# A change to a kernel

A Trainium2 kernel in raw Bass. Each change is traced through the code before it is run; then its result is given, and at the end why.

## The inputs

From the reference program:

~~~python
D_MODEL = 1024
BATCH = 1
SEQ = 512
DEPTH = 2
DEC_BATCH = 8
DEC_SEQ = 4
PAST_LEN = 512
PAGE_SIZE = 128
N_MIXERS = 2
N_CONV_LAYERS = (DEPTH + 1) // 2
N_SB_LAYERS = DEPTH // 2
CONV_WIDTH = 31
N_HEADS = 16
HEAD_DIM = D_MODEL // N_HEADS
Q_BLOCK = 128
N_GROUPS = 4
EXPERTS_PER_GROUP = 8
N_EXPERTS = N_GROUPS * EXPERTS_PER_GROUP
TOP_K_FINE = 2
D_EXPERT = D_MODEL // 4
NORM_EPS = 1e-6
LN_EPS = 1e-5
SB_BIAS_INIT = -6.0
kernel_name = "hybrid_conformer_conv_stickbreaking_hmoe_step"
_drawn_inputs = setup_inputs
def setup_inputs(seed: int = 0) -> dict:
    key = jax.random.key(seed)
    ks = jax.random.split(key, 32)
    f32 = jnp.float32
    def nrm(k, shape, scale):
        return jax.random.normal(k, shape, f32) * scale
    n_pages = PAST_LEN // PAGE_SIZE
    n_used = DEC_BATCH * n_pages
    n_pool = n_used + n_used // 4
    perm = jax.random.permutation(ks[5], n_pool)
    page_table = perm[:n_used].reshape(DEC_BATCH, n_pages).astype(jnp.int32)
    D = D_MODEL
    return {
        "x_prompt": nrm(ks[0], (BATCH, SEQ, D), 1.0),
        "x_sample": nrm(ks[1], (DEC_BATCH, DEC_SEQ, D), 1.0),
        "state_conv": nrm(ks[2], (N_CONV_LAYERS, DEC_BATCH, CONV_WIDTH - 1, D), 1.0),
        "cache_k": nrm(ks[3], (N_SB_LAYERS, n_pool, PAGE_SIZE, N_HEADS, HEAD_DIM), 1.0),
        "cache_v": nrm(ks[4], (N_SB_LAYERS, n_pool, PAGE_SIZE, N_HEADS, HEAD_DIM), 1.0),
        "page_table": page_table,
        "norm_mix": 1.0 + nrm(ks[6], (DEPTH, D), 0.05),
        "norm_ffn": 1.0 + nrm(ks[7], (DEPTH, D), 0.05),
        "norm_final": 1.0 + nrm(ks[8], (D,), 0.05),
        "conv_w_pw1": nrm(ks[9], (N_CONV_LAYERS, D, 2 * D), D ** -0.5),
        "conv_b_pw1": nrm(ks[10], (N_CONV_LAYERS, 2 * D), 0.02),
        "conv_w_dw": nrm(ks[11], (N_CONV_LAYERS, CONV_WIDTH, D), CONV_WIDTH ** -0.5),
        "conv_b_dw": nrm(ks[12], (N_CONV_LAYERS, D), 0.02),
        "conv_ln_g": 1.0 + nrm(ks[13], (N_CONV_LAYERS, D), 0.05),
        "conv_ln_b": nrm(ks[14], (N_CONV_LAYERS, D), 0.02),
        "conv_w_pw2": nrm(ks[15], (N_CONV_LAYERS, D, D), D ** -0.5),
        "conv_b_pw2": nrm(ks[16], (N_CONV_LAYERS, D), 0.02),
        "sb_w_qkv": nrm(ks[17], (N_SB_LAYERS, D, 3 * D), D ** -0.5),
        "sb_w_o": nrm(ks[18], (N_SB_LAYERS, D, D), D ** -0.5),
        "sb_logit_bias": SB_BIAS_INIT + nrm(ks[26], (N_SB_LAYERS, N_HEADS), 0.1),
        "moe_w_coarse": nrm(ks[19], (DEPTH, D, N_GROUPS), D ** -0.5),
        "moe_b_coarse": nrm(ks[20], (DEPTH, N_GROUPS), 0.01),
        "moe_w_fine": nrm(ks[21], (DEPTH, N_GROUPS, D, EXPERTS_PER_GROUP), D ** -0.5),
        "moe_b_fine": nrm(ks[22], (DEPTH, N_GROUPS, EXPERTS_PER_GROUP), 0.01),
        "moe_w_gate": nrm(ks[23], (DEPTH, N_EXPERTS, D, D_EXPERT), D ** -0.5),
        "moe_w_up": nrm(ks[24], (DEPTH, N_EXPERTS, D, D_EXPERT), D ** -0.5),
        "moe_w_down": nrm(ks[25], (DEPTH, N_EXPERTS, D_EXPERT, D), D_EXPERT ** -0.5),
    }
def setup_inputs(seed=0):
    import zlib
    import numpy as np
    out = dict(_drawn_inputs(seed))
    spreads = {}
    factors = {'sb_logit_bias': 31.688,
     'moe_b_coarse': 4.832,
     'moe_b_fine': 3.698,
     'cache_k': 8.0,
     'cache_v': 8.0,
     'sb_w_o': 8.0}
    for name, (base, spread) in spreads.items():
        noise = np.random.default_rng([zlib.crc32(name.encode()), seed]).standard_normal(out[name].shape)
        drawn = base * np.exp(spread * noise) if base else spread * noise
        out[name] = __import__('jax').numpy.asarray(drawn.astype(out[name].dtype))
    for name, factor in factors.items():
        out[name] = (out[name] * factor).astype(out[name].dtype)
    return out
~~~

## The kernel

This version passes the check below. Parts that the changes do not touch are left out, as marked.

~~~python
import concourse.bass as bass
from concourse import mybir
import numpy as np
from contextlib import ExitStack
F32 = mybir.dt.float32
BF16 = mybir.dt.bfloat16
I32 = mybir.dt.int32
U32 = mybir.dt.uint32
ALU = mybir.AluOpType
ACT = mybir.ActivationFunctionType
AX = mybir.AxisListType
P = 128
D = 1024
KT = D // P
SEQ = 512
DB, DS = 8, 4
NS = DB * DS
TOK = SEQ + NS
NB = SEQ // P + 1
ROWS = [P] * (SEQ // P) + [NS]
# ... lines 21 to 24 left out
STREAM = HIST + SEQ + DB * (HIST + DS)
SAMPLE0 = HIST + SEQ
NH, DH = 16, 64
PAST, PAGE = 512, 128
NPG = PAST // PAGE
NG, EPG = 4, 8
NE = NG * EPG
# ... lines 32 to 34 left out
CAP = 64
# ... lines 36 to 44 left out
A_RING = A_XS + KT * XCOLS + 256
# ... lines 46 to 51 left out
assert A_PICK + NB * PIECE <= A_XS
# ... lines 53 to 59 left out
class LoopChain:
    def __init__(self, eng, sem, it, per):
        self.eng, self.sem, self.it, self.per, self.n = eng, sem, it, per, 0
    def __call__(self, ins):
        self.n += 1
        assert self.n <= self.per
        ins.then_inc(self.sem, 1)
        self.eng.wait_ge(self.sem, self.it * self.per + self.n)
class Kernel:
    def __init__(self, nc, ctx, dram):
# ... lines 70 to 72 left out
        self.X = self.sb("X", [P, NB, D])
        self.arena = self.sb("arena", [P, A_END])
        self.ident = self.sb("ident", [P, P])
        self.before = self.sb("before", [P, P])
        self.negtri = self.sb("negtri", [P, P])
        self.ones = self.sb("ones", [P, P])
        self.negones = self.sb("negones", [P, P])
        self.count = self.sb("count", [P, PIECE])
        self.iota = self.count[:, 0:NE]
        self.valid = self.sb("valid", [P, NB])
        self.vec = self.sb("vec", [P, KT, NV])
        self.wr = self.sb("wr", [P, 2, KT, NR])
        self.br = self.sb("br", [P, 2, NR])
        self.ss = self.sb("ss", [P, NB])
        self.rstd = self.sb("rstd", [P, NB])
        self.wts = self.sb("wts", [P, NB, 2])
        self.pos = self.sb("pos", [P, NB, 2], I32)
        self.posf = self.sb("posf", [P, len(PIECES), NB, 2])
        self.start = self.sb("start", [P, NE + 2], I32)
        self.early = self.sb("early", [P, RING], I32)
        self.starts = self.sb("starts", [P, NE * NPASS], I32)
        self.over = self.sb("over", [P, 1], I32)
        self.psum = ctx.enter_context(nc.psum_tensor("psum", [P, 8 * 512], F32))
        self.ps = [self.psum[:, 512 * i:512 * i + 512] for i in range(8)]
        self.ys_dram = nc.dram_tensor("slots_out", [XCOLS, D], F32, kind="Internal").ap()
    def sb(self, name, shape, dt=F32):
        return self.ctx.enter_context(self.nc.sbuf_tensor(name, shape, dt))
# ... lines 100 to 108 left out
    def region(self, at, *dims):
# ... lines 110 to 112 left out
        assert at + n <= A_END
# ... lines 114 to 128 left out
def square_sums(K, act, sem, per_block, scratch):
    for b, r in enumerate(ROWS):
        if per_block:
            act.wait_ge(sem, per_block * (b + 1))
        K.nc.scalar.activation(scratch[b][0:r], K.X[0:r, b, :], ACT.Square, accum_out=K.ss[0:r, b:b + 1])
def stage_setup(K):
    nc, d = K.nc, K.d
    s_vec, s_x, s_c, s_t, s_v = (K.sem(f"setup_{n}") for n in ("vec", "x", "const", "turn", "out"))
    s_pool, s_br = K.sem("setup_pool"), K.sem("setup_br")
    rows = K.region(A_RING, D)
    with nc.Block() as block:
        @block.sync
        def _(sp):
            sp.dma_start(rows[V_DW:V_DW + W], d["conv_w_dw"][0]).then_inc(s_vec, 16)
            sp.dma_start(rows[V_MIX:V_MIX + 2], d["norm_mix"]).then_inc(s_vec, 16)
            sp.dma_start(rows[V_FFN:V_FFN + 2], d["norm_ffn"]).then_inc(s_vec, 16)
            sp.dma_start(rows[V_B1:V_B1 + 2], d["conv_b_pw1"].rearrange("a (h c) -> (a h) c", h=2)).then_inc(s_vec, 16)
            for r, n in ((V_BDW, "conv_b_dw"), (V_LNG, "conv_ln_g"), (V_LNB, "conv_ln_b")):
                sp.dma_start(rows[r:r + 1], d[n]).then_inc(s_vec, 16)
            sp.dma_start(K.X[:, 0:4, :], d["x_prompt"][0].rearrange("(b p) c -> p b c", p=P)).then_inc(s_x, 16)
            sp.dma_start(K.X[0:NS, 4, :], d["x_sample"].rearrange("s t c -> (s t) c")).then_inc(s_x, 16)
# ... lines 150 to 164 left out
        def _(pool):
# ... lines 166 to 172 left out
            nc.gpsimd.affine_select(out=K.ident[:], in_=K.ident[:], compare_op=ALU.not_equal, fill=1.0, base=0,
                                    pattern=[[-1, P]], channel_multiplier=1).then_inc(s_c, 1)
            nc.gpsimd.affine_select(out=K.before[:], in_=K.before[:], compare_op=ALU.is_ge, fill=1.0, base=0,
                                    pattern=[[-1, P]], channel_multiplier=1)
            nc.gpsimd.affine_select(out=K.negtri[:], in_=K.negtri[:], compare_op=ALU.is_gt, fill=-1.0, base=0,
                                    pattern=[[1, P]], channel_multiplier=-1)
            nc.gpsimd.affine_select(out=K.valid[:], in_=K.valid[:], compare_op=ALU.is_gt, fill=0.0,
                                    base=NS + P * (NB - 1), pattern=[[-P, NB]], channel_multiplier=-1)
            nc.gpsimd.iota(K.count[:], pattern=[[1, PIECE]], base=0, channel_multiplier=0,
                           allow_small_or_imprecise_dtypes=True)
        @block.vector
        def _(dve):
            nc.vector.memset(K.ss[:], 1.0).then_inc(s_v, 1)
            for k in range(KT):
                dve.wait_ge(s_t, k + 1)
                nc.vector.tensor_copy(K.vec[:, k, :], K.ps[k][:, 0:NV])
        @block.tensor
        def _(pe):
            pe.wait_ge(s_c, 1)
            pe.wait_ge(s_vec, 7 * 16)
            for k in range(KT):
                nc.tensor.transpose(K.ps[k][:, 0:NV], rows[0:NV, k * P:(k + 1) * P], K.ident[0:NV, 0:NV]).then_inc(s_t, 1)
def stage_norm(K, tag, gain_row):
# ... lines 196 to 199 left out
    small = K.ps[7][:, 0:KT * NS].rearrange("p (k t) -> p k t", k=KT)
    with nc.Block() as block:
        @block.scalar
        def _(act):
# ... lines 204 to 206 left out
            for b in (1, 3):
                nc.scalar.activation(HN[:, b, :], K.X[:, b, :], ACT.Copy, scale=K.rstd[:, b:b + 1]).then_inc(s_hn, 1)
            for k in range(1, KT, 2):
                act.wait_ge(s_t, k + 1)
                nc.scalar.activation(HT[:, k, 0:SEQ], K.ps[k % 6][:], ACT.Copy, scale=K.vec[:, k, gain_row:gain_row + 1]).then_inc(s_e, 1)
        @block.vector
        def _(dve):
            nc.vector.tensor_scalar(K.ss[:], K.ss[:], 1.0 / D, NORM_EPS, ALU.mult, ALU.add).then_inc(s_ms, 1)
# ... lines 215 to 217 left out
            for b in (0, 2, 4):
                r = ROWS[b]
                nc.vector.tensor_scalar(HN[0:r, b, :], K.X[0:r, b, :], K.rstd[0:r, b:b + 1], None, ALU.mult).then_inc(s_hn, 1)
            for k in range(0, KT, 2):
                dve.wait_ge(s_t, k + 1)
                nc.vector.tensor_scalar(HT[:, k, 0:SEQ], K.ps[k % 6][:], K.vec[:, k, gain_row:gain_row + 1], None, ALU.mult).then_inc(s_e, 1)
            dve.wait_ge(s_t, KT)
            nc.vector.tensor_tensor(HT[:, :, SEQ:TOK], small, K.vec[:, :, gain_row:gain_row + 1].to_broadcast([P, KT, NS]), ALU.mult)
        @block.tensor
        def _(pe):
            pe.wait_ge(s_hn, NB)
            for k in range(KT):
                if k >= 6:
                    pe.wait_ge(s_e, KT - 2)
                cols = slice(k * P, (k + 1) * P)
                nc.tensor.transpose(small[:, k, :], HN[0:NS, NB - 1, cols], K.ident[0:NS, 0:NS])
                for b in range(4):
                    last = nc.tensor.transpose(K.ps[k % 6][:, b * P:(b + 1) * P], HN[:, b, cols], K.ident[:])
                last.then_inc(s_t, 1)
def stage_conv_in(K):
# ... lines 238 to 244 left out
    at = A_XS
# ... lines 246 to 251 left out
    fresh = K.region(at, KT, NS); at += KT * NS
# ... lines 253 to 256 left out
    sprod = K.region(hn, DB, DS, W); hn += DB * DS * W
    sred = [K.region(hn + i * NS, DB, DS, 1) for i in range(2)]; hn += 2 * NS
    assert hn <= A_HT and POOLT % 3 == 0
    K.C = C
    K.w2 = K.region(at, KT, D); at += KT * D
    K.conv_end = at
    K.s_w2 = K.sem("conv_w_pw2")
    wsrc = d["conv_w_pw1"][0].rearrange("(k p) (h c m) -> c p k h m", p=P, h=2, m=P)
    NHR = DB // 2 * HIST
# ... lines 266 to 268 left out
    def samples(ct, lo, n):
        return U[:, ct, SAMPLE0:STREAM].rearrange("p (s t) -> p s t", t=HIST + DS)[:, :, lo:lo + n]
    with nc.Block() as block:
        @block.sync
        def _(sp):
            sp.dma_start(hist[0:NHR], d["state_conv"][0].rearrange("(a s) t c -> (s t) a c", a=2)).then_inc(s["hist"], 16)
            sp.dma_start(d["conv_state_s"][0, :, 0:HIST - DS, :], d["state_conv"][0, :, DS:HIST, :]).then_inc(s_st, 16)
# ... lines 276 to 284 left out
            for q in range(DB):
                sp.dma_start(d["conv_state_s"][0, q, HIST - DS:HIST, :], tail[DS * q:DS * (q + 1), 1, :]).then_inc(s_out, 16)
            sp.wait_ge(s_out, 16 * (1 + DB))
        @block.gpsimd
        def _(pool):
            nc.gpsimd.memset(U[:, :, 0:HIST], 0.0).then_inc(s["zero"], 1)
            pool.sem_inc(s["added"], POOLT - 1)
            with pool.Fori(0, loops) as it:
                for u in range(2):
# ... lines 294 to 297 left out
                    win = bass.AP(win.tensor, win.offset, [win.ap[0], [HIST + DS, DB], [1, DS], [1, W]])
                    taps = K.vec[:, bass.ds(ct, 1), V_DW:V_DW + W].unsqueeze(1).to_broadcast([P, DB, DS, W])
                    nc.gpsimd.tensor_tensor(sprod, win, taps, ALU.mult).then_inc(s["sprod"], 1)
# ... lines 301 to 306 left out
            for k in range(KT):
                last = nc.gpsimd.tensor_copy(fresh[:, k, :].rearrange("p (s t) -> p s t", t=DS), samples(k, HIST, DS))
            last.then_inc(s["zero"], 1)
        @block.tensor
        def _(pe):
# ... lines 312 to 331 left out
            for k in range(KT):
                nc.tensor.transpose(K.ps[k // 4][0:HIST, k % 4 * P:(k % 4 + 1) * P], stream(k, SEQ, SEQ + HIST), K.ident[:])
                last = nc.tensor.transpose(K.ps[2 + k // 4][0:NS, k % 4 * P:(k % 4 + 1) * P], fresh[:, k, :], K.ident[:])
            last.then_inc(s_tr, 1)
        @block.scalar
        def _(act):
            def sigmoid(ct, u):
# ... lines 339 to 341 left out
                for n in range(2):
                    last = nc.scalar.activation(sg[u][:, n * HALF:(n + 1) * HALF], K.ps[4 * u + 2 + n][:, 0:HALF],
                                                ACT.Sigmoid, bias=K.vec[:, ct, V_B1 + 1:V_B1 + 2])
                last.then_inc(s["sig"], 1)
            def body(it):
                for u in range(2):
                    ct = 2 * it + u
                    act.wait_ge(s["glu"], ct + 3)
                    for n in range(POOLT):
# ... lines 351 to 354 left out
                        nc.scalar.activation(prods[n % 3], stream(ct, n, n + SEQ), ACT.Copy, scale=K.vec[:, ct, V_DW + n:V_DW + n + 1]).then_inc(s["prod"], 1)
# ... lines 356 to 360 left out
            for q in range(4):
                r = HIST if q < 2 else NS
                nc.scalar.activation(tail[0:r, q // 2, q % 2 * 512:(q % 2 + 1) * 512], K.ps[q][0:r, :], ACT.Copy).then_inc(s_ev, 1)
        @block.vector
        def _(dve):
# ... lines 366 to 378 left out
            def body(it):
                for u in range(2):
                    ct = 2 * it + u
                    dve.wait_ge(s["sig"], ct + 1)
                    ba = K.vec[:, ct, V_B1:V_B1 + 1]
                    nc.vector.scalar_tensor_tensor(out=stream(ct, HIST, HIST + HALF), in0=K.ps[4 * u][:, 0:HALF], scalar=ba,
                                                   in1=sg[u][:, 0:HALF], op0=ALU.add, op1=ALU.mult)
                    nc.vector.scalar_tensor_tensor(out=stream(ct, HIST + HALF, HIST + SEQ), in0=K.ps[4 * u + 1][:, 0:SEQ - HALF], scalar=ba,
                                                   in1=sg[u][:, HALF:SEQ], op0=ALU.add, op1=ALU.mult)
                    nc.vector.scalar_tensor_tensor(
                        out=samples(ct, HIST, DS), in0=K.ps[4 * u + 1][:, SEQ - HALF:HALF].rearrange("p (s t) -> p s t", t=DS), scalar=ba,
                        in1=sg[u][:, SEQ:TOK].rearrange("p (s t) -> p s t", t=DS), op0=ALU.add, op1=ALU.mult).then_inc(s["gchain"], 1)
# ... lines 391 to 394 left out
                    bd = K.vec[:, ct, V_BDW:V_BDW + 1]
                    c = C[:, ct, 0:SEQ]
                    for n, j in enumerate(range(POOLT, W)):
                        wj, x = K.vec[:, ct, V_DW + j:V_DW + j + 1], stream(ct, j, j + SEQ)
                        if n >= 2:
                            dve.wait_ge(s["tap"], taps * ct + n - 1)
                        if n == 0:
                            last = nc.vector.tensor_scalar(c, x, wj, bd, ALU.mult, ALU.add)
                        elif n == 1:
                            last = nc.vector.tensor_scalar(C2, x, wj, None, ALU.mult)
                        else:
                            y = C2 if n % 2 else c
                            last = nc.vector.scalar_tensor_tensor(out=y, in0=x, scalar=wj, in1=y, op0=ALU.mult, op1=ALU.add)
# ... lines 408 to 414 left out
                    nc.vector.tensor_reduce(sred[u], sprod, AX.X, ALU.add).then_inc(s["sred"], 1)
# ... lines 416 to 421 left out
def stage_conv_out(K):
# ... lines 423 to 426 left out
    at = K.conv_end
    sq = K.region(at, KT, TOK); at += KT * TOK
    mean, rstd = K.region(A_HT, TOK), K.region(A_HT + TOK, TOK)
    halves = [slice(0, HALF), slice(HALF, TOK)]
    with nc.Block() as block:
# ... lines 432 to 435 left out
        def _(pool):
# ... lines 437 to 439 left out
            for b, r in enumerate(ROWS):
                last = nc.gpsimd.tensor_tensor(K.X[0:r, b, :], K.X[0:r, b, :], b2[0:r], ALU.add)
# ... lines 442 to 466 left out
        def _(act):
# ... lines 468 to 472 left out
            for k in range(KT):
                act.wait_ge(s["scaled"], k + 1)
                nc.scalar.activation(C[:, k, :], C[:, k, :], ACT.Silu, bias=K.vec[:, k, V_LNB:V_LNB + 1],
                                     scale=K.vec[:, k, V_LNG:V_LNG + 1]).then_inc(s["act"], 1)
            square_sums(K, act, s["added"], 2, [K.region(A_HT + 2 * TOK, D)] + [K.region(A_HN + D * b, D) for b in range(1, NB)])
        @block.vector
        def _(dve):
            dve.wait_ge(s["sum"], 1)
            for h in range(2):
                last = nc.vector.tensor_scalar(mean[:, halves[h]], K.ps[h][:, 0:HALF], 1.0 / D, None, ALU.mult)
# ... lines 483 to 487 left out
            for h in range(2):
                last = nc.vector.tensor_scalar(rstd[:, halves[h]], K.ps[2 + h][:, 0:HALF], 1.0 / D, LN_EPS, ALU.mult, ALU.add)
# ... lines 490 to 493 left out
            for k in range(KT):
                dve.wait_ge(s["square"], k + 1)
                nc.vector.tensor_tensor(C[:, k, :], C[:, k, :], rstd, ALU.mult).then_inc(s["scaled"], 1)
            dve.wait_ge(s["bias"], 1)
            for b, r in enumerate(ROWS):
                for n in range(2):
                    g = 2 * b + n
                    dve.wait_ge(s["y"], g + 1)
                    x = K.X[0:r, b, n * 512:(n + 1) * 512]
# ... lines 503 to 508 left out
def late_places(K):
    dims = ((NB, NG + 1), (NB, 1), (NB, 1), (NB, 1), (NE,), (NE + 2,), (1,), (RING,))
    at, views = A_RING - 256, []
# ... lines 512 to 514 left out
    assert at <= A_RING
    return views
def first_slots(K, do):
# ... lines 518 to 520 left out
    do(v.tensor_scalar(early, K.iota[:, 0:RING], float(CAP), None, ALU.mult))
    do(v.tensor_tensor(early, early, st[:, 0:RING], ALU.min))
    return v.tensor_copy(K.early[:], early)
def late_results(K, do):
    v = K.nc.vector
    ex, esum, gtop, w1, cnt, st, mx, _ = late_places(K)
    do(v.tensor_reduce(esum, ex[:, :, 0:NG], AX.X, ALU.add))
# ... lines 528 to 530 left out
    do(v.tensor_tensor(K.wts[:, :, 0:1], gtop, w1, ALU.mult))
    do(v.tensor_tensor(K.wts[:, :, 1:2], K.wts[:, :, 0:1], ex[:, :, NG:NG + 1], ALU.mult))
    for c in range(NPASS):
        v.tensor_scalar(K.starts[:].rearrange("p (e c) -> p e c", c=NPASS)[:, :, c], st[:, 0:NE], float(c * CAP), float(SLOTS), ALU.add, ALU.min)
    do(v.tensor_reduce(mx, cnt, AX.X, ALU.max))
    do(v.tensor_scalar(mx, mx, float(CAP), None, ALU.is_gt))
    do(v.tensor_copy(K.over[:], mx))
def stage_route(K, layer):
    nc = K.nc
    K.s_win = [K.sem(f"moe{layer}_win{w}") for w in range(2)]
    K.s_wdown = [K.sem(f"moe{layer}_wdown{w}") for w in range(2)]
# ... lines 542 to 546 left out
    at = [A_XS]
# ... lines 548 to 562 left out
    ex, _, _, _, cnt, st, _, _ = late_places(K)
    REST = tmp(NB, D)
    first = K.region16(at[0], NB, D); tmp(NB * D // 2)
    before, ones = (tmp(P // 2).bitcast(BF16) for _ in range(2))
    mm = tmp(NB, NE // 2)
    mm = K.region16(at[0] - NB * NE // 2, NB, NE)
# ... lines 569 to 571 left out
    with nc.Block() as block:
        @block.tensor
        def _(pe):
# ... lines 575 to 580 left out
            for b in range(NB):
                for b2 in range(b + 1):
                    nc.tensor.matmul(ranks[:, b, :], before if b2 == b else ones, mm[:, b2, :], start=(b2 == 0), stop=(b2 == b))
            for b in range(NB):
                last = nc.tensor.matmul(counts, ones, mm[:, b, :], start=(b == 0), stop=(b == NB - 1))
# ... lines 586 to 618 left out
        def _(dve):
# ... lines 620 to 627 left out
            v.tensor_tensor(lg[:, 0:NB - 1, :], logits[:, 0:NB - 1, :], br.unsqueeze(1).to_broadcast([P, NB - 1, NR]), ALU.add)
            do(v.tensor_tensor(lg[0:NS, NB - 1, :], logits[0:NS, NB - 1, :], br[0:NS], ALU.add))
# ... lines 630 to 637 left out
            do(v.tensor_tensor(og, K.iota[:, 0:NG].unsqueeze(1).to_broadcast([P, NB, NG]), gi.to_broadcast([P, NB, NG]), ALU.is_equal))
            for g in range(NG):
                last = v.tensor_tensor(prod[:, :, g, :], lg[:, :, NG + EPG * g:NG + EPG * (g + 1)],
                                       og[:, :, g:g + 1].to_broadcast([P, NB, EPG]), ALU.mult)
            do(last)
            do(v.tensor_reduce(f8, prod.rearrange("p b g e -> p b e g"), AX.X, ALU.add))
# ... lines 644 to 649 left out
            for j, e in ((0, e1), (1, e2)):
                do(v.tensor_copy(fidx, fi[:, :, j:j + 1]))
                do(v.scalar_tensor_tensor(out=e, in0=gi, scalar=float(EPG), in1=fidx, op0=ALU.mult, op1=ALU.add))
            for m, e in ((m1, e1), (m2, e2)):
                do(v.tensor_tensor(m, K.iota.unsqueeze(1).to_broadcast([P, NB, NE]), e.to_broadcast([P, NB, NE]), ALU.is_equal))
                do(v.tensor_tensor(m, m, K.valid[:].unsqueeze(2).to_broadcast([P, NB, NE]), ALU.mult))
            v.tensor_tensor(mm, m1, m2, ALU.add).then_inc(s["member"], 1)
# ... lines 657 to 660 left out
            do(v.tensor_tensor_scan(scan, zero, cnt, 0.0, ALU.mult, ALU.add))
            do(v.tensor_tensor(st[:, 0:NE], scan, cnt, ALU.subtract))
            do(v.tensor_tensor(rk, ranks, st[:, 0:NE].unsqueeze(1).to_broadcast([P, NB, NE]), ALU.add))
            for j, m in ((0, m1), (1, m2)):
                do(v.tensor_tensor(t1, rk, m, ALU.mult))
                do(v.tensor_reduce(K.posf[:, 0, :, j:j + 1], t1, AX.X, ALU.add))
# ... lines 667 to 670 left out
def stage_moe(K, layer):
    nc, d = K.nc, K.d
    L = f"moe{layer}_"
    names = ("pad", "padded", "picked", "turned", "xa", "xv", "chain")
# ... lines 675 to 677 left out
    at = A_HN
# ... lines 679 to 689 left out
    assert PIECE + 4 * CAP + P <= o and PIECES[2][0] <= o and RING * CAP <= PIECE
# ... lines 691 to 699 left out
    half = (slice(0, CAP), slice(CAP, 2 * CAP))
    def project(m, us, xe):
        for k in range(KT):
            for q, u in enumerate(us):
                last = nc.tensor.matmul(K.ps[m][half[q], 0:FE], xe[:, k, q, :], (wg, wu)[m][u][:, k, :], start=(k == 0), stop=(k == KT - 1))
# ... lines 705 to 709 left out
    def down(us, v, hT):
        for n in range(2):
            for j in range(NJ):
                for q, u in enumerate(us):
                    last = nc.tensor.matmul(K.ps[4 + 2 * v + n][half[q], :], hT[:, j, half[q]], wd[u][:, j, n * 512:(n + 1) * 512],
# ... lines 715 to 752 left out
    def pair_dve(dve, g, w, bufs, first):
# ... lines 754 to 756 left out
        nc.vector.tensor_tensor(h, gs, flat(K.ps[1][:, 0:FE]), ALU.mult).then_inc(es["h"], 1)
# ... lines 758 to 763 left out
    def pair_stores(pool, g, w, bufs, first):
        for q in range(2):
# ... lines 766 to 771 left out
            pool.dma_start(K.ys_dram[bass.ds(st, CAP), :].rearrange("r (k c) -> r k c", c=P), bufs[4][w][half[q]]).then_inc(es["store"], 16)
# ... lines 773 to 782 left out
    with nc.Block() as block:
# ... lines 784 to 797 left out
        def _(pe):
            for t, (i, m) in enumerate(groups):
# ... lines 800 to 806 left out
                if m == 0:
                    pe.wait_ge(s["picked"], NB * (i + 1))
# ... lines 809 to 815 left out
        def columns_out(eng, t, scaled):
# ... lines 817 to 819 left out
            scaled(XT[:, m, o:o + n], K.ps[t % 8][:, 0:n], K.vec[:, m, gain:gain + 1]).then_inc(s[("xa", "xv")[t % 2]], 1)
# ... lines 821 to 830 left out
        def _(dve):
            do = Chain(dve, s["chain"])
            def one_hot(i):
# ... lines 834 to 839 left out
                for b in range(NB):
                    nc.vector.scalar_tensor_tensor(out=pick[i % 2][:, b, 0:n], in0=K.count[:, 0:n], scalar=K.posf[:, i, b, 1:2],
                                                   in1=pick[i % 2][:, b, 0:n], op0=ALU.is_equal, op1=ALU.add).then_inc(s["picked"], 1)
            one_hot(0)
            one_hot(1)
            first_slots(K, do).then_inc(es["start"], 1)
            for t in range(1, len(groups), 2):
                if t == KT + 1:
# ... lines 848 to 855 left out
                    one_hot(2)
                if t == 2 * KT + 1:
                    dve.wait_ge(es["store"], 64)
                columns_out(dve, t, lambda out, i, g: nc.vector.tensor_scalar(out, i, g, None, ALU.mult))
# ... lines 860 to 892 left out
    with nc.Block() as block:
# ... lines 894 to 934 left out
        def _(dve):
            flag = reg(dve, K.over[0:1, 0:1], 1)
            with dve.If(flag > 0):
                dve.sem_inc(r["yv"], 1)
                dve.sem_inc(r["h"], 1)
                with dve.Fori(0, NE * turns) as n:
# ... lines 941 to 946 left out
                    nc.vector.tensor_tensor(h, gs, flat(K.ps[1][:, 0:FE]), ALU.mult).then_inc(r["h"], 1)
# ... lines 948 to 953 left out
        def _(pool):
            flag = reg(pool, K.over[0:1, 0:1], 1)
            with pool.If(flag > 0):
                pool.sem_inc(r["stored"], 1)
                with pool.Fori(0, NE * turns) as n:
                    for q in range(2):
# ... lines 960 to 962 left out
                        pool.dma_start(K.ys_dram[bass.ds(st, CAP), :].rearrange("r (k c) -> r k c", c=P), yo[0][half[q]]).then_inc(r["store"], 16)
# ... lines 964 to 968 left out
    with nc.Block() as block:
# ... lines 970 to 978 left out
        def _(dve):
            do = Chain(dve, s_c)
            for b, rr in enumerate(ROWS):
                dve.wait_ge(s_g[b], 32)
                x = K.X[0:rr, b, :]
                for j in range(2):
                    do(nc.vector.scalar_tensor_tensor(out=x, in0=Y[0:rr, b, j, :], scalar=K.wts[0:rr, b, j:j + 1], in1=x, op0=ALU.mult, op1=ALU.add))
def attention_layout(K):
    at = A_XS
    K.QT, K.KTr = K.region(at, KT, TOK), K.region(at + KT * TOK, KT, TOK)
    K.VN = K.HN()
    at += 2 * KT * TOK
    K.a0 = at
    K.kv_early = at + KT * TOK + NB * D + 4 * KT * P
    K.kv_late = at
    K.s_pages = {n: [K.sem(f"pages_{n}{v}") for v in range(2)] for n in "kv"}
    K.ptab = K.sb("ptab", [1, DB * NPG], I32)
    K.sbb = K.sb("sbb", [P, NH])
    K.s_small = K.sem("attn_small")
def load_pages(K, sp, seq, v, base, name):
    pages = K.region(base, NPG, D)
    npool = K.d["cache_k"].shape[1]
    src = K.d["cache_" + name][0].rearrange("n r h c -> n r (h c)")
    for g in range(NPG):
        page = sp.value_load(K.ptab[0:1, bass.ds(seq * NPG + g, 1)], min_val=0, max_val=npool - 1)
        sp.dma_start(pages[:, g, :], src[page]).then_inc(K.s_pages[name][v], 16)
def stage_qkv(K):
# ... lines 1006 to 1009 left out
    at = K.a0
# ... lines 1011 to 1014 left out
    scale = [DH ** -0.5, 1.0, 1.0]
    wsrc = d["sb_w_qkv"][0].rearrange("(k p) (m c) -> m p k c", p=P, c=P)
    U = 4
    with nc.Block() as block:
        @block.sync
        def _(sp):
            sp.dma_start(K.ptab[:], d["page_table"].rearrange("s g -> (s g)").unsqueeze(0)).then_inc(K.s_small, 16)
# ... lines 1022 to 1028 left out
            load_pages(K, sp, 0, 0, K.kv_early + NPG * D, "v")
# ... lines 1030 to 1054 left out
        def _(dve):
            dve.sem_inc(s["v"], U)
            for part in range(3):
                with dve.Fori(0, KT // U) as it:
                    for u in range(U):
                        m = U * it + u
                        dve.wait_ge(s["proj"], KT * part + m + U + 1)
                        nc.vector.tensor_scalar(dst[part][:, m, HALF:TOK], K.ps[2 * u + 1][:, 0:HALF], scale[part], None, ALU.mult).then_inc(s["v"], 1)
    s = {n: K.sem(f"kvrows_{n}") for n in ("turned", "a", "v", "out")}
    with nc.Block() as block:
# ... lines 1065 to 1068 left out
                r = ROWS[b]
                if t >= 8:
                    pe.wait_ge(s["av"[t % 2]], (t - 8) // 2 + 1)
                for q in range(4):
                    last = nc.tensor.transpose(K.ps[t % 8][0:r, q * P:(q + 1) * P], (K.KTr, VT)[src][:, 4 * h + q, b * P:b * P + r], K.ident[:])
                last.then_inc(s["turned"], 1)
        def rows_out(eng, mine, copy):
            for t, (src, b, h) in enumerate(groups):
                if t % 2 == mine:
                    r = ROWS[b]
                    eng.wait_ge(s["turned"], t + 1)
                    copy((KN, K.VN)[src][0:r, b, h * 512:(h + 1) * 512], K.ps[t % 8][0:r, :]).then_inc(s["av"[mine]], 1)
        @block.scalar
        def _(act):
            rows_out(act, 0, lambda o, i: nc.scalar.activation(o, i, ACT.Copy))
        @block.vector
        def _(dve):
            rows_out(dve, 1, nc.vector.tensor_copy)
        @block.sync
        def _(sp):
            for src, (buf, name) in enumerate(((KN, "k_rows"), (K.VN, "v_rows"))):
                sp.wait_ge(s["a"], NB * (src + 1))
                sp.wait_ge(s["v"], NB * (src + 1))
                sp.dma_start(d[name + "_p"][0, 0].rearrange("(b p) h c -> p b (h c)", p=P), buf[:, 0:4, :]).then_inc(s["out"], 16)
                sp.dma_start(d[name + "_s"][0].rearrange("s t h c -> (s t) (h c)"), buf[0:NS, 4, :]).then_inc(s["out"], 16)
            sp.wait_ge(s["out"], 64)
def stage_sample_attention(K):
    nc, d = K.nc, K.d
    names = ("mask", "maskT", "ready", "qb", "ka", "kd", "z", "az", "e", "l", "r", "sp", "spm", "scan", "t", "tt",
             "ea", "atr", "at", "av", "om", "sel", "o", "r2", "c")
    s = {n: K.sem(f"sample_{n}") for n in names}
    OT = K.HT()
    R = NH * DS
    NK = PAST + NS
    base = [K.kv_early, K.kv_late]
    kp = [K.region(b, NPG, D) for b in base]
    vp = [K.region(b + NPG * D, NPG, D) for b in base]
    at = K.kv_late + 2 * NPG * D
    KS = K.region(at, KT, NPG * P); at += KT * NPG * P
    kv_gap = at
    at = K.kv_early + 2 * NPG * D
    spaces = [[kv_gap, K.kv_early], [at, A_END]]
    def rows(*dims, r=P):
        n = 1
        for x in dims:
            n *= x
        space = [x for x in spaces if x[0] + n <= x[1]][0]
        v = K.region(space[0], *dims)[0:r]
        space[0] += n
        return v
    az, spb = (rows(NK, r=R) for _ in range(2))
    A = [rows(NK, r=R) for _ in range(2)]
    AT = [rows((NPG + 1) * R) for _ in range(2)]
# ... lines 1122 to 1138 stand in the diff
        return isinstance(x, int) and x < n
    with nc.Block() as block:
        @block.sync
        def _(sp):
            def body(it, us):
                for u in us:
                    seq = 2 * it + u
                    if not static_below(seq, 2):
                        sp.wait_ge(s["t"], KT * (seq - 1))
                        K.settle(sp)
                    load_pages(K, sp, seq, u, base[u], "k")
                    if not static_below(seq, 2):
                        sp.wait_ge(s["av"], seq - 1)
                        K.settle(sp)
                    load_pages(K, sp, seq, u, base[u] + NPG * D, "v")
            body(0, (1,))
            with sp.Fori(1, DB // 2) as it:
                body(it, (0, 1))
        @block.gpsimd
        def _(pool):
            g = nc.gpsimd
# ... lines 1160 to 1179 stand in the diff
                pe.wait_ge(s["ea"], e + 1)
                if not static_below(e, 1):
                    pe.wait_ge(s["at"], e)
                K.settle(pe)
                for g in range(NPG):
                    nc.tensor.transpose(K.ps[7][:, g * R:(g + 1) * R], A[w][:, g * P:(g + 1) * P], K.ident[0:R, 0:R])
                nc.tensor.transpose(K.ps[7][0:NS, NPG * R:(NPG + 1) * R], A[w][:, PAST:NK], K.ident[0:R, 0:R]).then_inc(s["atr"], 1)
# ... lines 1187 to 1204 stand in the diff
                    e = 2 * it + v
                    pe.wait_ge(K.s_pages["k"][v], NPG * 16 * (it + 1))
                    for m in range(KT):
                        m2, e2 = (m - 3, e) if m >= 3 else (m + 5, e - 1)
                        if not static_below(e2, 0):
                            pe.wait_ge(s["kd" if m2 % 2 else "ka"], 4 * e2 + m2 // 2 + 1)
                        for g in range(NPG):
                            last = nc.tensor.transpose(K.ps[TB[m % 3]][:, g * P:(g + 1) * P], kp[v][:, g, m * P:(m + 1) * P], K.ident[:])
                        last.then_inc(s["t"], 1)
                    if not static_below(e, 1):
                        weights_turned(e - 1, 1 - v)
                    if not static_below(e, 2):
                        pick(e - 2)
                    pe.wait_ge(s["qb"], e + 1)
                    pe.wait_ge(s["ka"], 4 * e + 4)
                    pe.wait_ge(s["kd"], 4 * e + 4)
                    if not static_below(e, 1):
                        pe.wait_ge(s["tt"], e)
                    for m in range(KT):
                        mm(z[:, 0:PAST], qb[v][:, m * R:(m + 1) * R], KS[:, m, :], start=(m == 0), stop=(m == KT - 1))
                    if not static_below(e, 2):
                        pe.wait_ge(s["o"], e - 1)
                    for m in range(KT):
                        last = mm(znew, qb[v][:, m * R:(m + 1) * R], K.KTr[:, m, SEQ:TOK], start=(m == 0), stop=(m == KT - 1))
# ... lines 1229 to 1235 stand in the diff
            pe.wait_ge(s["ready"], 1)
            body(0)
            with pe.Fori(1, DB // 2) as it:
                body(it)
            weights_turned(DB - 1, 1)
            pick(DB - 2)
            values(DB - 1, 1, DB // 2 - 1)
            pe.wait_ge(s["o"], DB - 1)
            pick(DB - 1)
        def keys_out(eng, e, mine, copy):
            if not static_below(e, 1):
                eng.wait_ge(s["z"], e)
            for m in range(mine, KT, 2):
                eng.wait_ge(s["t"], KT * e + m + 1)
                copy(KS[:, m, :], K.ps[TB[m % 3]][:]).then_inc(s["kd" if mine else "ka"], 1)
        @block.scalar
        def _(act):
            def turned_out(e, w):
                act.wait_ge(s["atr"], e + 1)
                if not static_below(e, 2):
                    act.wait_ge(s["av"], e - 1)
                nc.scalar.activation(AT[w][:, 0:NPG * R], K.ps[7][:, 0:NPG * R], ACT.Copy)
                nc.scalar.activation(AT[w][0:NS, NPG * R:(NPG + 1) * R], K.ps[7][0:NS, NPG * R:(NPG + 1) * R], ACT.Copy).then_inc(s["at"], 1)
            def body(it):
                for v in range(2):
                    e = 2 * it + v
                    keys_out(act, e, 0, lambda a, b: nc.scalar.activation(a, b, ACT.Copy))
                    if not static_below(e, 1):
                        turned_out(e - 1, 1 - v)
                        act.wait_ge(s["sp"], e)
                    act.wait_ge(s["z"], e + 1)
                    nc.scalar.activation(az, z, ACT.Abs, bias=bcol).then_inc(s["az"], 1)
                    act.wait_ge(s["az"], e + 1)
                    nc.scalar.activation(az, az, ACT.Exp, scale=-1.0).then_inc(s["e"], 1)
                    act.wait_ge(s["e"], e + 1)
                    nc.scalar.activation(az, az, ACT.Ln, bias=1.0).then_inc(s["l"], 1)
                    act.wait_ge(s["tt"], e + 1)
                    nc.scalar.activation(A[v], A[v], ACT.Exp).then_inc(s["ea"], 1)
            body(0)
            with act.Fori(1, DB // 2) as it:
                body(it)
            turned_out(DB - 1, 1)
        @block.vector
        def _(dve):
# ... lines 1280 to 1286 stand in the diff
            def body(it):
                for v in range(2):
                    e = 2 * it + v
                    if not static_below(e, 2):
                        dve.wait_ge(s["z"], e - 1)
                    diag = qb[v].rearrange("p (m c) -> p m c", c=R + 8)
                    for q in range(2):
                        last = vec.tensor_copy(diag[64 * q:64 * q + 64, :, DS * q:DS * q + DS], K.QT[64 * q:64 * q + 64, :, bass.ds(SEQ + DS * e, DS)])
                    last.then_inc(s["qb"], 1)
                    keys_out(dve, e, 1, vec.tensor_copy)
                    if not static_below(e, 2):
                        heads_out(e - 2)
                    dve.wait_ge(s["az"], e + 1)
                    vec.tensor_scalar(spb, z, bcol, 0.0, ALU.add, ALU.max).then_inc(s["r"], 1)
                    dve.wait_ge(s["r"], e + 1)
                    dve.wait_ge(s["l"], e + 1)
                    vec.tensor_tensor(spb, spb, az, ALU.add).then_inc(s["sp"], 1)
                    dve.wait_ge(s["sp"], e + 1)
                    new = spb[:, PAST:NK]
                    vec.tensor_tensor(new, new, m01[:, bass.ds(e, 1), :].rearrange("p a c -> p (a c)"), ALU.mult).then_inc(s["spm"], 1)
                    dve.wait_ge(s["spm"], e + 1)
                    vec.tensor_tensor_scan(spb[:, ::-1], ones_row, spb[:, ::-1], 0.0, ALU.mult, ALU.add).then_inc(s["scan"], 1)
                    dve.wait_ge(s["scan"], e + 1)
                    if not static_below(e, 2):
                        dve.wait_ge(s["atr"], e - 1)
                    vec.scalar_tensor_tensor(out=A[v], in0=z, scalar=bcol, in1=spb, op0=ALU.add, op1=ALU.subtract).then_inc(s["r2"], 1)
                    dve.wait_ge(s["r2"], e + 1)
                    new = A[v][:, PAST:NK]
                    vec.tensor_tensor(new, new, neg[:, bass.ds(e, 1), :].rearrange("p a c -> p (a c)"), ALU.add).then_inc(s["tt"], 1)
                    if not static_below(e, 1):
                        own_features(e - 1)
# ... lines 1318 to 1326 stand in the diff
            do(vec.tensor_copy(m01.rearrange("p s k -> p (s k)"), K.ps[7][0:R, 0:DB * NS]))
            do(vec.tensor_scalar(neg, m01, -1.0, -NEG, ALU.add, ALU.mult))
            dve.sem_inc(s["ready"], 1)
            body(0)
            with dve.Fori(1, DB // 2) as it:
                body(it)
            heads_out(DB - 2)
            own_features(DB - 1)
            heads_out(DB - 1)
def stage_prompt_attention(K):
    nc, d = K.nc, K.d
    names = ("qk", "v", "z", "az", "r", "e", "l", "sp", "spm", "cum", "ea", "am", "av", "o")
    s = {n: K.sem(f"prompt_{n}") for n in names}
    OT = K.HT()
    nkb = SEQ // P
    off, width = [0, 512, 1024, 896], [SEQ - P * kb for kb in range(4)]
    NC = sum(width)
    at = K.a0
    az = [K.region(at + v * NC, NC) for v in range(2)]; at += 2 * NC
    sp_ = [K.region(at + v * NC, NC) for v in range(2)]; at += 2 * NC
    A = [K.region(at + v * NC, NC) for v in range(2)]; at += 2 * NC
    qs = [K.region(at + v * SEQ, SEQ) for v in range(2)]; at += 2 * SEQ
    ks = [K.region(at + v * SEQ, SEQ) for v in range(2)]; at += 2 * SEQ
    vs = [K.region(at + v * SEQ, nkb, P) for v in range(2)]; at += 2 * SEQ
    assert at <= K.kv_early
    K.wo = K.region(K.kv_early, KT, D)
    K.s_wo = K.sem("wo")
    z = [K.psum[:, 1536 * v:1536 * v + NC] for v in range(2)]
    mm = nc.tensor.matmul
    iters = KT // 2
    def static_below(x, n):
        return isinstance(x, int) and x < n
    with nc.Block() as block:
        @block.sync
        def _(sp):
            sp.dma_start(K.wo, d["sb_w_o"][0].rearrange("(k p) c -> p k c", p=P)).then_inc(K.s_wo, 16)
        def heads(body):
            def four(it):
                for w in range(4):
                    body(2 * it + w // 2, w // 2, 4 * it + w, w % 2)
            return four
        def run(eng, body):
            four = heads(body)
            four(0)
            with eng.Fori(1, iters) as it:
                four(it)
        @block.tensor
        def _(pe):
            def sums(e, v):
                pe.wait_ge(s["spm"], e + 1)
                for kb in range(nkb):
                    last = mm(z[v][:, off[kb]:off[kb] + width[kb]], K.negtri[:], sp_[v][:, off[kb]:off[kb] + width[kb]], start=False, stop=(kb == nkb - 1), skip_group_check=True)
                    for k2 in range(kb + 1, nkb):
                        lo = off[kb] + P * (k2 - kb)
                        mm(z[v][:, lo:lo + width[k2]], K.negones[:], sp_[v][:, off[k2]:off[k2] + width[k2]], start=False, stop=False, skip_group_check=True)
                return last
            def values(m, pv, e, v):
# ... lines 1384 to 1389 left out
                for kb in range(nkb):
                    last = mm(out[:, P * kb:SEQ], vs[pv][:, kb, 64 * v:64 * v + 64], A[v][:, off[kb]:off[kb] + width[kb]],
                              start=(kb == 0), stop=(kb == nkb - 1), skip_group_check=True)
                last.then_inc(s["av"], 1)
            def body(m, pv, e, v):
# ... lines 1395 to 1398 left out
                half = slice(64 * v, 64 * v + 64)
                for kb in (0, 1, 3, 2):
                    last = mm(z[v][:, off[kb]:off[kb] + width[kb]], ks[pv][half, P * kb:P * kb + P], qs[pv][half, P * kb:SEQ],
# ... lines 1402 to 1408 left out
            sums(NH - 1, 1).then_inc(s["cum"], 1)
            values(KT - 1, 1, NH - 2, 0)
            values(KT - 1, 1, NH - 1, 1)
        @block.scalar
        def _(act):
# ... lines 1414 to 1432 left out
            weights(NH - 1, 1)
        @block.vector
        def _(dve):
# ... lines 1436 to 1441 left out
            def stage_v(m, pv):
                if not static_below(m, 2):
                    dve.wait_ge(s["av"], 2 * m - 2)
                nc.vector.tensor_copy(vs[pv], K.VN[:, 0:nkb, bass.ds(m * P, P)]).then_inc(s["v"], 1)
# ... lines 1446 to 1467 left out
        def _(pool):
            def diagonals(t):
                K.settle(pool)
                for kb in range(nkb):
                    x = t[:, off[kb]:off[kb] + P]
                    last = nc.gpsimd.affine_select(out=x, in_=x, compare_op=ALU.is_gt, fill=0.0, base=0, pattern=[[1, P]], channel_multiplier=-1)
# ... lines 1474 to 1483 left out
            masked_weights(NH - 1, 1)
def stage_project(K, tag, src, w, s_w):
    nc = K.nc
    s = {n: K.sem(f"{tag}_{n}") for n in ("y", "added")}
    with nc.Block() as block:
# ... lines 1489 to 1504 left out
        def _(dve):
            for b, r in enumerate(ROWS):
                for n in range(2):
                    g = 2 * b + n
                    dve.wait_ge(s["y"], g + 1)
                    x = K.X[0:r, b, n * 512:(n + 1) * 512]
                    nc.vector.tensor_tensor(x, x, K.ps[g % 8][0:r, :], ALU.add).then_inc(s["added"], 1)
def stage_final(K):
# ... lines 1513 to 1515 left out
    with nc.Block() as block:
# ... lines 1517 to 1529 left out
        def _(dve):
            nc.vector.tensor_scalar(K.ss[:], K.ss[:], 1.0 / D, NORM_EPS, ALU.mult, ALU.add).then_inc(s["ms"], 1)
# ... lines 1532 to 1535 left out
            for b, r in enumerate(ROWS):
                nc.vector.scalar_tensor_tensor(out=Y[0:r, b, :], in0=K.X[0:r, b, :], scalar=K.rstd[0:r, b:b + 1], in1=g[0:r],
                                               op0=ALU.mult, op1=ALU.mult).then_inc(s["y"], 1)
def build(nc, dram, stages):
    with ExitStack() as ctx:
        K = Kernel(nc, ctx, dram)
# ... lines 1542 to 1568 left out
OUTPUTS = {
    "y_prompt": (1, SEQ, D), "y_sample": (DB, DS, D), "conv_state_p": (1, 1, HIST, D), "conv_state_s": (1, DB, HIST, D),
    "k_rows_p": (1, 1, SEQ, NH, DH), "v_rows_p": (1, 1, SEQ, NH, DH),
    "k_rows_s": (1, DB, DS, NH, DH), "v_rows_s": (1, DB, DS, NH, DH),
# ... lines 1573 to 1588 left out
~~~

## The check

Each version is built for the chip and then run in the instruction-level simulator with its race detector on. The run must end, and the outputs must be finite and agree with the reference within bounds. A version can fail by a data race, a semaphore race, a deadlock, NaN or inf, wrong values, a read of memory that it has not written, or a refusal by the build. The simulator fills memory that was never written with NaN and refuses most reads of bytes that still belong to an earlier tile. The race detector takes semaphore waits and drains, with what follows from them, as order. Queue order serves between TensorE's matmuls and transposes, except in the row-tile case below; on another engine it does not order a compute instruction's write after an earlier compute instruction's read, whatever the distance. It also counts as data races, when nothing orders them, two engines on one PSUM bank and 32-partition quadrant, reads included; two matmuls from different row tiles of one tiling mode into one bank and quadrant; and two Pool instructions in which different Q7 cores both read or both write the same 16 partitions, the cores being counted from each operand's start partition. A wait on an engine's compute instruction covers its earlier compute instructions. Most reads of SBUF or PSUM bytes last written under another tensor's name are refused, padding included.

## Change 1, to the kernel above

~~~diff
--- before.py
+++ after.py
@@ -1122,17 +1122,18 @@
     QW = KT * (R + 8)
     qb = [rows(QW) for _ in range(2)]
     neg, m01 = rows(DB, NS, r=R), rows(DB, NS, r=R)
-    one_hot = rows(NH, DS, r=R)
-    sel, hot_h, bcol = rows(DS, r=R), rows(NH, r=R), rows(1, r=R)
-    own = K.sb("own_head", [R, D])
-    Om_all = K.sb("own_rows", [P, D])
-    Om = Om_all[0:R]
-    maskT = Om_all[:, 0:DB * R].rearrange("p (s c) -> p s c", s=DB)
+    assert 2 * R == P
+    one_hot = rows(NH, DS)
+    sel, hot_h, bcol = rows(DS), rows(NH, r=R), rows(1, r=R)
+    own_half = K.sb("own_head", [P, 2, D // 2])
+    own = own_half[:, 0, :]
+    Om = K.sb("own_rows", [P, D // 2])
+    maskT = Om[:, 0:DB * R].rearrange("p (s c) -> p s c", s=DB)
     ones_row = K.ones[0:R, 0:1].to_broadcast([R, NK])
     z = K.psum[0:R, 1024:1024 + NK]
     znew = K.psum[0:R, 1024 + PAST:1024 + NK]
     TB = (0, 1, 4)
-    O = K.psum[0:R, 5 * 512:7 * 512]
+    O = K.ps[5]
     picked = K.ps[3][:, 64:64 + KT * DS]
     mm = nc.tensor.matmul
     def static_below(x, n):
@@ -1160,20 +1161,28 @@
             v4 = maskT.rearrange("p s (h t) -> p s h t", t=DS)
             g.memset(maskT, 1.0)
             g.memset(one_hot, 0.0)
-            g.memset(own[:], 1.0).then_inc(s["mask"], 1)
+            g.memset(own_half[:], 1.0).then_inc(s["mask"], 1)
             pool.wait_ge(s["mask"], 1)
             g.affine_select(out=v4, in_=v4, compare_op=ALU.is_ge, fill=0.0, base=0,
                             pattern=[[-DS, DB], [0, NH], [0, DS]], channel_multiplier=1)
-            o3 = own[:].rearrange("r (h c) -> r h c", h=NH)
-            g.affine_select(out=o3, in_=o3, compare_op=ALU.is_ge, fill=0.0, base=0,
-                            pattern=[[-DS, NH], [0, DH]], channel_multiplier=1).then_inc(s["mask"], 1)
+            for half in range(2):
+                o3 = own_half[:, half, :].rearrange("r (h c) -> r h c", h=NH // 2)
+                last = g.affine_select(out=o3, in_=o3, compare_op=ALU.is_ge, fill=0.0, base=-half * (R + R // 2),
+                                       pattern=[[-DS, NH // 2], [0, DH]], channel_multiplier=1)
+            last.then_inc(s["mask"], 1)
             pool.wait_ge(s["mask"], 2)
             g.affine_select(out=v4, in_=v4, compare_op=ALU.is_gt, fill=0.0, base=0,
                             pattern=[[DS, DB], [0, NH], [1, DS]], channel_multiplier=-1)
-            g.affine_select(out=o3, in_=o3, compare_op=ALU.is_ge, fill=0.0, base=DS - 1,
-                            pattern=[[DS, NH], [0, DH]], channel_multiplier=-1)
+            for half in range(2):
+                o3 = own_half[:, half, :].rearrange("r (h c) -> r h c", h=NH // 2)
+                g.affine_select(out=o3, in_=o3, compare_op=ALU.is_ge, fill=0.0, base=DS - 1 + half * (R + R // 2),
+                                pattern=[[DS, NH // 2], [0, DH]], channel_multiplier=-1)
             g.affine_select(out=one_hot, in_=one_hot, compare_op=ALU.not_equal, fill=1.0, base=0,
                             pattern=[[-DS, NH], [-1, DS]], channel_multiplier=1).then_inc(s["mask"], 1)
+            pool.wait_ge(s["mask"], 3)
+            g.affine_select(out=one_hot, in_=one_hot, compare_op=ALU.not_equal, fill=1.0, base=-R,
+                            pattern=[[-DS, NH], [-1, DS]], channel_multiplier=1)
+            g.tensor_tensor(own, own, own_half[:, 1, :], ALU.add).then_inc(s["mask"], 1)
         @block.tensor
         def _(pe):
             def weights_turned(e, w):
@@ -1187,18 +1196,21 @@
             def pick(e):
                 pe.wait_ge(s["om"], e + 1)
                 for m in range(KT):
-                    last = mm(picked[:, DS * m:DS * (m + 1)], Om[:, m * P:(m + 1) * P], sel, start=True, stop=True)
+                    half, c = slice(R * (m // 4), R * (m // 4 + 1)), m % 4 * P
+                    last = mm(picked[:, DS * m:DS * (m + 1)], Om[half, c:c + P], sel[half], start=True, stop=True)
                 last.then_inc(s["sel"], 1)
             def values(e, w, it):
                 pe.wait_ge(s["at"], e + 1)
                 pe.wait_ge(K.s_pages["v"][w], NPG * 16 * (it + 1))
                 if not static_below(e, 1):
                     pe.wait_ge(s["om"], e)
-                for n in range(2):
-                    cols = slice(n * 512, (n + 1) * 512)
-                    for g in range(NPG):
-                        mm(O[:, cols], AT[w][:, g * R:(g + 1) * R], vp[w][:, g, cols], start=(g == 0), stop=False)
-                    last = mm(O[:, cols], AT[w][0:NS, NPG * R:(NPG + 1) * R], K.VN[0:NS, NB - 1, cols], start=False, stop=True)
+                for g in range(NPG + 1):
+                    for n in range(2):
+                        cols, out = slice(n * 512, (n + 1) * 512), O[R * n:R * (n + 1), :]
+                        if g < NPG:
+                            mm(out, AT[w][:, g * R:(g + 1) * R], vp[w][:, g, cols], start=(g == 0), stop=False)
+                        else:
+                            last = mm(out, AT[w][0:NS, NPG * R:(NPG + 1) * R], K.VN[0:NS, NB - 1, cols], start=False, stop=True)
                 last.then_inc(s["av"], 1)
             def body(it):
                 for v in range(2):
@@ -1229,7 +1241,7 @@
                     last.then_inc(s["z"], 1)
                     if not static_below(e, 1):
                         values(e - 1, 1 - v, it if v else it - 1)
-            pe.wait_ge(s["mask"], 3)
+            pe.wait_ge(s["mask"], 4)
             for q in range(DB):
                 last = nc.tensor.transpose(K.ps[7][0:R, q * NS:(q + 1) * NS], maskT[0:NS, q, :], K.ident[0:NS, 0:NS])
             last.then_inc(s["maskT"], 1)
@@ -1280,7 +1292,7 @@
             vec = nc.vector
             def own_features(e):
                 dve.wait_ge(s["av"], e + 1)
-                vec.tensor_tensor(Om, O, own[:], ALU.mult).then_inc(s["om"], 1)
+                vec.tensor_tensor(Om[:], O, own, ALU.mult).then_inc(s["om"], 1)
             def heads_out(e):
                 dve.wait_ge(s["sel"], e + 1)
                 vec.tensor_copy(OT[:, :, bass.ds(SEQ + DS * e, DS)], picked.rearrange("p (m t) -> p m t", m=KT)).then_inc(s["o"], 1)
@@ -1318,9 +1330,9 @@
             do = Chain(dve, s["c"])
             vec.memset(qb[0], 0.0)
             vec.memset(qb[1], 0.0)
-            dve.wait_ge(s["mask"], 3)
+            dve.wait_ge(s["mask"], 4)
             do(vec.tensor_reduce(sel.unsqueeze(2), one_hot.rearrange("p h t -> p t h"), AX.X, ALU.add))
-            do(vec.tensor_reduce(hot_h.unsqueeze(2), one_hot, AX.X, ALU.add))
+            do(vec.tensor_reduce(hot_h.unsqueeze(2), one_hot[0:R], AX.X, ALU.add))
             do(vec.tensor_tensor(hot_h, hot_h, K.sbb[0:R, :], ALU.mult))
             do(vec.tensor_reduce(bcol, hot_h, AX.X, ALU.add))
             dve.wait_ge(s["maskT"], 1)
~~~

### Trace

1. The hunks in order.
   - Layout: `one_hot` and `sel` go from 64 rows to 128. `own` becomes half 0 of `own_half` [128, 2, 512]. `Om` shrinks to [128, 512], with `maskT` over its columns. `O` moves from 64 rows of banks 5 and 6 to all 128 rows of bank 5.
   - Pool: `own_half` is built in two halves. A second `one_hot` select and an add follow, and `mask` now ends at 4.
   - `pick`: the contraction is now 64 rows at partition 0 or 64 of `Om` and `sel`, with output in `picked` (bank 3, columns 64 to 95).
   - `values`: the two column halves go to rows 0-63 and 64-127 of bank 5, interleaved over g.
   - PE waits `mask` 4.
   - DVE: `own_features` covers 128 rows; `mask` 4 is awaited; `hot_h` reads `one_hot[0:R]`.

2. Space and shapes. `own_half` is 2*512*4 = 4096 bytes per partition, as `own` was. `Om` takes 2048 instead of 4096. `rows` counts free elements only, so `one_hot` and `sel` keep their sizes. `maskT` needs DB*R = 8*64 = 512 columns, exactly the width of `Om`. R = NH*DS = 64, so `assert 2 * R == P` holds. Total space falls by 2 KiB.

3. Do the Pool masks hold the right values? In half 0, r - 4h >= 0 and 3 + 4h - r >= 0 keep rows 4h to 4h+3 for h = 0..7, that is rows 0-31. In half 1 the bases are -96 and 3+96, so rows 96+4h to 99+4h are kept, that is rows 96-127.
   `O` row 64 + 4h' + t holds head row h' against columns 512 to 1023, where heads 8..15 live. Head h' = 8 is at row 96, which matches half 1's h = 0. Head 15 is at rows 124-127, the last. The two halves of `own_half` are nonzero on different rows, so their sum is the wanted mask.
   `one_hot` gets 1 where p = 4h + t, and after the base -64 select also where p = 64 + 4h + t. So `sel[p, t]` is 1 for t = p mod 4 on all 128 rows. Values are right.

4. Are the Pool instructions ordered? Memsets end in `mask` 1, awaited. The first selects end in `mask` 2, awaited. The second `own_half` selects precede the `one_hot` select that makes `mask` 3. `pool.wait_ge(s["mask"], 3)` therefore covers them, since a wait on an engine's compute instruction covers its earlier compute instructions. Then the second `one_hot` select and the add run on different bytes, and the add makes `mask` 4.
   Every operand starts at partition 0, so each core keeps its own 16 partitions. PE and DVE both wait for 4, which is the number of increments: memset, loop, one_hot, add. No deadlock here.

5. `values`, first trip (e = 0, w = 0): g = 0 issues n = 0 into rows 0-63 with start, then n = 1 into rows 64-127 with start. Question: does the second start clear the first group's written-bits in bank 5? The Trainium skill's PSUM page limits a zero region to the bank and the 32-partition quadrants written: quadrants 0-1 for n = 0, 2-3 for n = 1. The groups are independent, and g = 1..3 accumulate in both.
   At g = 4 the contraction is NS = 32 rows from partition 0 of `AT` and `K.VN`. The row origin is still 0, so no second row origin within a mode writes these quadrants. The two column halves never share a quadrant. The final matmul is n = 1, g = 4, and `last.then_inc(s["av"], 1)` follows it; matmuls complete in program order, so both halves are done.

6. `own_features` reads `O` from PSUM once and `own` from SBUF, both at partition 0, writing `Om` as fp32. That is legal for VectorE. It waits `av` e+1, and the next `values(e)` waits `om` e, so bank 5 alternates. `maskT` bytes in `Om` are transposed before `maskT` is incremented, and DVE waits for that before its first body. The first `own_features(0)` comes in e = 1, later still. Overwriting `Om` for e-1 is preceded on DVE by `heads_out(e - 2)`, which waits `sel`. Closed.

7. `pick`, first trip (e = 0, met when e in the body is 2). The new lines are `half, c = slice(R * (m // 4), R * (m // 4 + 1)), m % 4 * P` and `mm(picked[:, DS * m:DS * (m + 1)], Om[half, c:c + P], sel[half], start=True, stop=True)`.
   - m = 0..3: half = 0:64, c = 0, 128, 256, 384, output columns 64+0 to 64+15 of bank 3.
   - m = 4..7: half = 64:128, c = 0 to 384, output columns 64+16 to 64+31 of bank 3.
   Both operands share the start partition, so each is legal alone. The math is right: columns of heads 0-7 in rows 0-63, heads 8-15 in rows 64-127.

8. Which row tiles are these? A contraction of 64 rows starting at partition 0 is one row tile; the one starting at partition 64 is another. The tensor engine page takes the row position from where the operands start in SBUF. Both have 64 rows and 128 output columns, so they are one tiling mode. Both write all four quadrants of bank 3.
   Before the change every `pick` matmul used `Om[0:R]`, at row origin 0. Now m = 3 at row 0 is followed directly by m = 4 at row 64, in the same bank and quadrants.

9. Does anything order m = 3 before m = 4? Between them stands no wait; the only increment is after m = 7, and `pe.wait_ge(s["om"], e + 1)` stands before m = 0. Queue order could be offered, but the check says it serves between TensorE instructions except across row tiles. The PSUM page says that two writes from different row tiles of one mode into one bank and quadrant raise the collision error, with disjoint columns no defence. It reports error 1004 at 4 or more columns per matmul, and here each has DS = 4. The suspicion stands.
   Each `start=True` also clears bits on the bank, but nothing accumulates in `picked` and no `znew` group is open during `pick`, so that alone would be harmless.

10. Remaining places. `znew` shares bank 3 with `picked`, and its matmuls wait for `o` e-1, which follows the read of `picked`. That does not separate m = 3 from m = 4. `hot_h` reads rows 0-63 of `one_hot`, whose new -64 select leaves those rows alone, since 4h + t reaches at most 63.

11. Weighing. Masks, counts, space, `values` and the DVE changes hold. The one fault is in `pick`: matmuls of row tiles 0 and 64 write bank 3 on the same quadrants with nothing but queue order between them. It is present on every schedule from the first `pick(0)`, in the trip where e is 2, with no earlier fault found. The forecast is a data race reported on the PSUM bank.

Verdict before the run: it fails with a data race (chance of passing: 4 in 100).

### Result

The version failed with a data race.

~~~text
PsumBankConflict: PSUM bank conflict (core 0): PE WRITE(psum) and the earlier PE WRITE(psum) both use PSUM bank 3, partitions 0-31, and nothing orders them: the earlier instruction is PE instruction #2244 and engine PE is only synchronized with PE instructions through #2223. PSUM collision: two Tensor Engine matmuls from different row tiles (stationary operands at SBUF partitions 0 and 64, tiling mode 64x128) write the same PSUM bank quadrant (partitions 0-127 and 0-127) without ordering. The PE array runs different row tiles of one tiling mode concurrently; on trn2 this is NRT error 1004 (PSUM_COLLISION) at 4 or more fp32 columns per matmul and silently wrong sums at 1-2 columns.
Prior Instruction I-6041 :  PE Matmult out=[dt.float32@psum_set+1612:[[4096, 128], [1, 4]]] in=[dt.float32@arena_set+31648:[[43552, 64], [1, 4]], dt.float32@own_rows_set+384:[[512, 64], [1, 128]]] start_tensor_calc=True stop_tensor_calc=True tile_size=(64, 128) tile_position=(0, 0) 
Current Instruction I-6042 :  PE Matmult out=[dt.float32@psum_set+1616:[[4096, 128], [1, 4]]] in=[dt.float32@arena_set+2818976:[[43552, 64], [1, 4]], dt.float32@own_rows_set+32768:[[512, 64], [1, 128]]] start_tensor_calc=True stop_tensor_calc=True tile_size=(64, 128) tile_position=(64, 0) 
~~~

## Trying a fix

Steps 7 to 9 found this fault. The message's columns 1612 and 1616 are bank 3 offsets 76 and 80, the outputs of m = 3 and m = 4 in `pick`; tile positions (0, 0) and (64, 0) are `half` at m // 4 = 0 and 1. Each row tile needs its own bank.

~~~diff
--- before.py
+++ after.py
@@ -1135,5 +1135,5 @@
     TB = (0, 1, 4)
     O = K.ps[5]
-    picked = K.ps[3][:, 64:64 + KT * DS]
+    picked = [K.ps[b][:, 64:64 + KT // 2 * DS] for b in (3, 6)]
     mm = nc.tensor.matmul
     def static_below(x, n):
@@ -1198,5 +1198,5 @@
                 for m in range(KT):
                     half, c = slice(R * (m // 4), R * (m // 4 + 1)), m % 4 * P
-                    last = mm(picked[:, DS * m:DS * (m + 1)], Om[half, c:c + P], sel[half], start=True, stop=True)
+                    last = mm(picked[m // 4][:, DS * (m % 4):DS * (m % 4 + 1)], Om[half, c:c + P], sel[half], start=True, stop=True)
                 last.then_inc(s["sel"], 1)
             def values(e, w, it):
@@ -1296,5 +1296,8 @@
             def heads_out(e):
                 dve.wait_ge(s["sel"], e + 1)
-                vec.tensor_copy(OT[:, :, bass.ds(SEQ + DS * e, DS)], picked.rearrange("p (m t) -> p m t", m=KT)).then_inc(s["o"], 1)
+                for n in range(2):
+                    last = vec.tensor_copy(OT[:, KT // 2 * n:KT // 2 * (n + 1), bass.ds(SEQ + DS * e, DS)],
+                                           picked[n].rearrange("p (m t) -> p m t", m=KT // 2))
+                last.then_inc(s["o"], 1)
             def body(it):
                 for v in range(2):
~~~

Row tile 0 now writes only bank 3 and row tile 64 only bank 6, which the move of `O` left unused. The single `sel` increment follows all eight matmuls, and the single `o` increment follows both copies, so counts stay and each later `pick` still waits for the earlier reads of both banks. The remaining risk is a fault that the first report hid, in the column halves of `values` or in the left-out lines. Chance of passing: 88 in 100.

The patched version passed the check.

The patched version passed, on the simulator and not on a chip. It cures the fault: within `pick`, row tiles 0 and 64 now share no bank. "Row tile 0 now writes only bank 3" is too wide: the 64-row transposes of `A[w]` write bank 7. "Each row tile needs its own bank" is too: a wait would also do. The patch uses up bank 6, which the change had freed, and adds a second copy in `heads_out`.

## Why change 1 failed

The rule comes from the message and from the PSUM page of the Trainium skill: two TensorE writes from different row tiles of one tiling mode must not overlap in one bank and quadrant, and queue order does not separate them. Before the change one row tile did all of `pick`, so queue order was enough. A chip would be harmed too: the page gives error 1004 at 4 or more fp32 columns per matmul, and each matmul here writes `DS` = 4.

The trace in hindsight. The forecast of a data race was right, and steps 7 to 9 decided it; they hold. Step 10 gives the wrong reason for `hot_h`: the -64 select fills only rows 64 + 4h + t, and it spares rows 0-63 because 4h + t is never below 0, not because it reaches at most 63. The failing run stopped at `pick`, so by itself it did not settle the masks or `values`. The patched version keeps the two-half `values`, the `own_half` mask, both `one_hot` selects and the count of 4 on `mask`, and its pass supports steps 3 to 6 in the simulator. No step that decided the outcome rested on left-out lines.

To carry over. When a change splits a matmul's contraction rows by partition, compare the start partitions of consecutive matmuls: two row tiles of one mode must not write the same PSUM bank and quadrant without a wait or an explicit drain between them, even in disjoint columns.
